# A change to a kernel

A Trainium2 kernel in Tile. Each change is traced through the code before it is run; then its result is given, and at the end why.

## The inputs

From the reference program:

~~~python
D_MODEL = 1024
BATCH = 1
SEQ = 512
DEPTH = 2
N_MIXERS = 2
N_SSD_LAYERS = (DEPTH + 1) // 2
N_HGRN_LAYERS = DEPTH // 2
SSD_EXPAND = 2
SSD_D_INNER = SSD_EXPAND * D_MODEL
SSD_HEAD_DIM = 64
SSD_N_HEADS = SSD_D_INNER // SSD_HEAD_DIM
SSD_N_GROUPS = 4
SSD_HEADS_PER_GROUP = SSD_N_HEADS // SSD_N_GROUPS
SSD_D_STATE = 128
SSD_CONV_WIDTH = 4
SSD_CHUNK = 128
SSD_BC_DIM = SSD_N_GROUPS * SSD_D_STATE
SSD_CONV_DIM = SSD_D_INNER + 2 * SSD_BC_DIM
SSD_IN_DIM = SSD_D_INNER + SSD_CONV_DIM + SSD_N_HEADS
HGRN_EXPAND = 128
HGRN_N_HEADS = D_MODEL // HGRN_EXPAND
HGRN_HEAD_V = D_MODEL // HGRN_N_HEADS
HGRN_CHUNK = 64
HGRN_IN_DIM = 4 * D_MODEL
D_FF = 4 * D_MODEL
PLE_DIM = 256
DEEPNORM_ALPHA = (2.0 * DEPTH) ** 0.25
DEEPNORM_BETA = (8.0 * DEPTH) ** -0.25
LN_EPS = 1e-5
RMS_EPS = 1e-5
kernel_name = "hybrid_ssd_hgrn2_deepnorm_trunk"
~~~

The reference program's inputs, by name, type and shape:

~~~text
x: float32 [1, 512, 1024]
p: float32 [2, 1, 512, 256]
ssd_w_in: float32 [1, 1024, 5152]
ssd_conv_w: float32 [1, 4, 3072]
ssd_conv_b: float32 [1, 3072]
ssd_dt_bias: float32 [1, 32]
ssd_a_log: float32 [1, 32]
ssd_d: float32 [1, 32]
ssd_norm_w: float32 [1, 2048]
ssd_w_out: float32 [1, 2048, 1024]
hgrn_w_in: float32 [1, 1024, 4096]
hgrn_lower_bounds: float32 [1, 1024]
hgrn_norm_w: float32 [1, 128]
hgrn_w_out: float32 [1, 1024, 1024]
ln_g: float32 [2, 2, 1024]
ln_b: float32 [2, 2, 1024]
mlp_w1: float32 [2, 1024, 4096]
mlp_w2: float32 [2, 4096, 1024]
ple_w_proj: float32 [2, 256, 1024]
ple_w_gate: float32 [2, 1024, 1024]
~~~

## The kernel

This version passes the check below. Parts that the changes do not touch are left out, as marked.

~~~python
from contextlib import ExitStack, nullcontext
import numpy as np
import concourse.bass as bass
from concourse import mybir
from concourse._compat import with_exitstack
F32 = mybir.dt.float32
F32R = mybir.dt.float32r
U8 = mybir.dt.uint8
AF = mybir.ActivationFunctionType
ALU = mybir.AluOpType
PSUM = bass.MemoryType.PSUM
P = 128
T = 512
NCH = 4
D = 1024
DI = 2048
NG = 4
FF = 4096
PLE = 256
ALPHA = 4.0 ** 0.25
EPS = 1e-5
LEAD = 100
RAWS = 3
FIRST = 1000
SOON = 40
EARLY = 60
PERIODS = ("TTTTTTTT",) + 3 * ("TTQTQTQTQTQTQTQ",) + ("QQQQQQQ",)
SUMS = (60, 300, 300, 300)
JOBS = "q2 q3 q4 q5 v2 q6 q7 v3 o".split()
FILL = (2.94, 1.15, 1.35, 1.95, 2.22)
VALUE_SUMS = 60
STEPS, PAIR4 = (2.0, 2.0, 1.4, 1.33), (2.65, 1.5, 1.25, 1.33)
AHEAD = 6.0
LAST = 0.78
CONSTS = dict(ident=P, triu=P, eps=1, convw=96, convb=24, dskip=16, snw=16, dtc=2, hlb=8, hnw=1)
@with_exitstack
def trunk(ctx: ExitStack, tc, a):
    nc = tc.nc
    pool = lambda name, bufs, **kw: ctx.enter_context(tc.tile_pool(name=name, bufs=bufs, **kw))
    cpool = pool("consts", 1)
    raws = pool("raws", RAWS)
    whip = pool("whip", 6)
    wlop = pool("wlop", 6)
    b8 = pool("b8", 9)
    accp = pool("accp", 1)
    w4 = pool("w4", 2)
    sm = pool("sm", 2)
    pad = pool("pad", 1)
    psj = pool("psj", 4, space=PSUM)
    pst = pool("pst", 1, space=PSUM)
    psy = pool("psy", 1, space=PSUM)
    psm = pool("psm", 1, space=PSUM)
    uid = [0]
    def nm(s):
        uid[0] += 1
        return f"{s}_{uid[0]}"
    def mk(p, shape, tag, dt=F32, **kw):
        return p.tile(list(shape), dt, tag=tag, name=nm(tag), **kw)
    def f32(t):
        return t.bitcast(F32)
    two = dict(xs=2, sz=2, cv=2, cm=2, cbm=2)
    mlp = dict(r=8, blk=2, sg=2)
    bufs = dict(ssd=dict(two, xs=4, sz=4, y=2, xdt=2, ecs=2, ss=2), mlp0=mlp, hgrn=dict(two, xs=4, sz=4, cv=4, y=2, pv=2, btok=2, sc=2, scb=2, qd=2), mlp1=mlp)
    phase = []
    def begin(name):
        if phase:
            phase[1].__exit__(None, None, None)
            phase.clear()
        phase.append(tc.tile_pool(name=name, bufs=1, reuse_waits="tile"))
        phase.append(phase[0].__enter__())
        phase.reverse()
        phase.append(bufs[name])
    def tmp(tag, shape, dt=F32):
        return mk(phase[0], shape, tag, dt, bufs=phase[2].get(tag, 1))
    def bank(p, tag):
        return mk(p, [P, T], tag)
    def bc(ap, axis, n):
        v = ap.unsqueeze(axis)
        shape = list(v.shape)
        shape[axis] = n
        return v.to_broadcast(shape)
    def unit(src, lead=LEAD, after=None):
        n = src.shape[1]
        with tc.high_priority(offset=lead):
            raw = mk(raws, [P, 1024], "raw")
            nc.sync.dma_start(raw[:, :n], src)
        return split(raw[:, :n], lead, after)
    def split(f, lead=LEAD, after=None):
        n = f.shape[1]
        with tc.high_priority(offset=lead):
            hi = mk(whip, [P, 1024], "whi", F32R)
            nc.scalar.copy(hi[:, :n], f)
            lo = mk(wlop, [P, 1024], "wlo", F32R)
            with behind(after):
                nc.vector.tensor_sub(lo[:, :n], f, f32(hi[:, :n]))
        return hi, lo
    def mm3(out, sh, sl, mh, ml, start, stop, **kw):
        nc.tensor.matmul(out, sh, mh, start=start, stop=False, **kw)
        nc.tensor.matmul(out, sh, ml, start=False, stop=False, **kw)
        return nc.tensor.matmul(out, sl, mh, start=False, stop=stop, **kw)
    class Split:
        def __init__(self, n):
            self.hi = [mk(b8, [P, 4, T], "b8", F32R) for _ in range((n + 3) // 4)]
            self.lo = [mk(b8, [P, 4, T], "b8", F32R) for _ in range((n + 3) // 4)]
        def h(self, k, sl=slice(0, T)):
            return self.hi[k // 4][:, k % 4, sl]
        def l(self, k, sl=slice(0, T)):
            return self.lo[k // 4][:, k % 4, sl]
    def project(src, xs, ps, m=P, tok=slice(0, T)):
        hi, lo = src
        for k in range(8):
            c = slice(k * m, (k + 1) * m)
            mm3(ps[:m, tok], hi[:, c], lo[:, c], xs.h(k, tok), xs.l(k, tok), k == 0, k == 7)
    nc.gpsimd.memset(mk(pad, [P, 16], "pad"), 0.0)
    begin("ssd")
    acc = mk(accp, [P, NCH, D], "acc")
    with tc.high_priority(offset=FIRST):
        zero = nc.const_aps.tensor(0.0, (P, 1), F32)
        ps = bank(psm, "pm")
        for _ in range(4):
            nc.tensor.matmul(ps[:, :256], zero.to_broadcast([P, P]), zero.to_broadcast([P, 256]), start=True, stop=True)
    x_s = Split(8)
    four = [(mk(whip, [P, 2, T], "whi", F32R), mk(wlop, [P, 2, T], "wlo", F32R)) for _ in range(4)]
    with tc.high_priority(offset=FIRST):
        slots = [acc[:, k, :].rearrange("p (a t) -> p a t", a=2) for k in range(4)]
        slots += [mk(w4, [P, 2, T], "ab"[k % 2]) for k in range(4)]
        for k in range(8):
            nc.sync.dma_start(slots[k], a["xw"][k])
            if k == 3:
                dtw = mk(raws, [P, 1024], "raw")
                nc.sync.dma_start(dtw[:, :256], a["wdt"])
        for k in range(8):
            hi, lo = (v[:, k % 2, :] for v in four[k // 2])
            (nc.scalar.copy if k else nc.vector.tensor_copy)(x_s.h(k), slots[k][:, 0, :])
            nc.vector.tensor_sub(x_s.l(k), slots[k][:, 0, :], f32(x_s.h(k)))
            for i in range(0, T, T if k else 256):
                cs = slice(i, i + (T if k else 256))
                nc.scalar.copy(hi[:, cs], slots[k][:, 1, cs])
                nc.vector.tensor_sub(lo[:, cs], slots[k][:, 1, cs], f32(hi[:, cs]))
    cst = mk(cpool, [P, sum(CONSTS.values())], "cst")
    nc.sync.dma_start(cst, a["cst"])
    cols, at = {}, 0
    for name, n in CONSTS.items():
        cols[name] = cst[:, at : at + n]
        at += n
    ident, triu, eps = cols["ident"], cols["triu"], cols["eps"]
    convw = cols["convw"].rearrange("p (i k) -> p i k", k=4)
    convb, dskip, snw, hlb, hnw = (cols[n] for n in ("convb", "dskip", "snw", "hlb", "hnw"))
    dtc = cols["dtc"]
    ones = tmp("cm", [P, P])
    nc.gpsimd.memset(ones, 1.0)
    one = mk(cpool, [P, 1], "one")
    nc.gpsimd.memset(one, 1.0)
    ones_s = mk(cpool, [P, 64], "ones_s")
    nc.gpsimd.memset(ones_s, 1.0 / 512)
    def ln_params(i):
        g = mk(w4, [P, D], "a")
        b = mk(w4, [P, D], "b")
        nc.sync.dma_start(g, a["ln"][2 * i : 2 * i + 1, :].to_broadcast([P, D]))
        nc.sync.dma_start(b, a["ln"][2 * i + 1 : 2 * i + 2, :].to_broadcast([P, D]))
        return g, b
    def layer_norm(i, c, gb, sums=None):
        src = acc[:, c, :]
        mv = mk(sm, [P, 2], "lnmv")
        sd = mk(sm, [P, 1], "lnsd")
        if sums is None:
            st = mk(sm, [P, 2, 6], "lnst")
            for h in range(2):
                nc.vector.bn_stats(st[:, h, :], src[:, h * 512 : (h + 1) * 512])
            nc.vector.bn_aggr(mv, st.rearrange("p a b -> p (a b)"))
            nc.scalar.activation(sd, mv[:, 1:2], AF.Sqrt, bias=eps)
        else:
            sq = mk(sm, [P, 2], "lnsq")
            nc.vector.tensor_scalar(mv[:, 0:1], sums[:, c, 0:1], sums[:, c, 1:2], -1.0 / D, ALU.add, ALU.mult)
            for h in range(2):
                nc.scalar.activation(
                    tmp("cbm" if i == 2 else "sg", [P, T]), src[:, h * 512 : (h + 1) * 512], AF.Square, bias=mv[:, 0:1], accum_out=sq[:, h : h + 1]
                )
            nc.vector.tensor_add(mv[:, 1:2], sq[:, 0:1], sq[:, 1:2])
            nc.scalar.activation(sd, mv[:, 1:2], AF.Sqrt, scale=1.0 / D, bias=eps)
        rs = mk(sm, [P, 1], "lnrs")
        nc.vector.reciprocal(rs, sd)
        shift = ALU.subtract if sums is None else ALU.add
        nc.vector.scalar_tensor_tensor(src, src, mv[:, 0:1], gb[0], shift, ALU.mult)
        nc.vector.scalar_tensor_tensor(src, src, rs, gb[1], ALU.mult, ALU.add)
    turned_last = []
    def behind(ins):
        return tc.issue_after(ins.ins) if ins is not None else nullcontext()
    def transpose_split(src, dst, c, apart, keep=None):
        sl = slice(c * P, (c + 1) * P)
        for q in range(2):
            pt = bank(psm, "pm") if (c == 3 if keep is not None else apart and q) else bank(pst, "pt")
            for j in range(4):
                k = 4 * q + j
                nc.tensor.transpose(pt[:, j * P : (j + 1) * P], src[:, k * P : (k + 1) * P], ident)
            v = pt.rearrange("p (j t) -> p j t", j=4)
            h = dst.hi[q][:, :, sl]
            with tc.high_priority(offset=LEAD if apart or keep is not None else SOON):
# ... lines 199 to 202 left out
            yield
    def out_part(units, n, xs, c, h, first, scale, last=False, sums=None):
        sl = slice(c * P, (c + 1) * P)
        ps = bank(psj, "pj")
        for k in range(n):
            hi, lo = units[k // 2]
            ks = slice((k % 2) * 512, (k % 2 + 1) * 512)
            mm3(ps, xs.h(k, sl), xs.l(k, sl), hi[:, ks], lo[:, ks], k == 0, k == n - 1)
        d = acc[:, c, h * 512 : (h + 1) * 512]
        with tc.high_priority(offset=SOON if last else 0):
            if scale is not None:
                nc.vector.scalar_tensor_tensor(d, ps, scale[:, c : c + 1], d, ALU.mult, ALU.add)
            elif first:
                nc.vector.scalar_tensor_tensor(d, d, ALPHA, ps, ALU.mult, ALU.add)
            elif sums is not None:
                nc.vector.tensor_tensor_reduce(d, ps, d, 1.0, 0.0, ALU.add, ALU.add, sums[:, c, h : h + 1])
            else:
                nc.vector.tensor_add(d, ps, d)
    def out_project(w, xs, first, after=None, turned=None, sums=None, scale=None):
        if after is not None:
            units = [unit(w[i]) for i in range(4)]
            for c in range(NCH):
                for h in range(2):
                    out_part(units[2 * h : 2 * h + 2], 4, xs, c, h, first, scale, True, sums)
                after(c)
                for _ in turned(c):
                    pass
        else:
            for h in range(2):
                units = [unit(w[2 * h + i]) for i in range(2)]
                for c in range(NCH):
                    out_part(units, 4, xs, c, h, first, scale)
    def norm(i, keep=None):
        gb = ln_params(i)
        h_s = Split(8)
        sums = mk(sm, [P, NCH, 2], "lnsum") if i else None
        def chunk(c):
            with tc.high_priority(offset=LEAD if c == 3 and i % 2 == 0 else 0 if c > 1 and i == 1 else SOON):
                layer_norm(i, c, gb, sums)
        return h_s, chunk, lambda c: transpose_split(acc[:, c, :], h_s, c, c == 3 and i % 2 == 0, keep), sums
    def half_blocks(blk, z0, z1, p):
        ks = slice(2 * p, 2 * p + 2)
        a11, a12, a21, a22 = z0[:, :, 256:], z1[:, :, 256:], z0[:, :, :256], z1[:, :, :256]
        def put(name, f):
            hi, lo = blk[name][:, 0, ks, :], blk[name][:, 1, ks, :]
            nc.scalar.copy(hi, f)
            nc.vector.tensor_sub(lo, f, f32(hi))
# ... lines 250 to 259 left out
        put("s4", a12)
    def weight_sums(w, lead, after=None, queue=nc.gpsimd):
        t = [None] * 4
        for i in (2, 1, 3, 0):
            t[i] = [tmp("r", [P, 1024]) for _ in range(2)]
        def load(i, u, src):
            queue.dma_start(t[i][u], src)
        with tc.high_priority(offset=lead):
            for u in range(2):
# ... lines 269 to 281 left out
    def block_product(w, blk, lead, first, after=None, turns=None, sums=None, low=None):
# ... lines 283 to 285 left out
        def product(x, f, name, start, i, j, turns=None):
# ... lines 287 to 290 left out
            for c in range(2):
# ... lines 292 to 301 left out
                with tc.high_priority(offset=SOON if after else 0):
                    if after and f in (w[1][0], t1, t4, w[1][1]):
                        nc.vector.tensor_tensor_reduce(
                            d, ps, d, 1.0, 0.0, ALU.add, ALU.add, sums[:, 2 - 2 * i + c, j : j + 1]
                        )
                    elif (i, j) in seen:
                        nc.vector.tensor_add(d, ps, d)
                    else:
                        nc.vector.scalar_tensor_tensor(d, d, ALPHA, ps, ALU.mult, ALU.add)
            seen.add((i, j))
        p1 = lambda: product("a11", w[0][0], "x", True, 0, 0)
        p2 = lambda: product("a12", w[1][0], "z", True, 0, 0)
# ... lines 314 to 325 left out
    def last_gate(wp, wg, h_s, p_s, kept, turned):
        t3, t1, t2, t4 = (tmp("r", [P, 1024]) for _ in range(4))
        with tc.high_priority(offset=SOON):
            nc.gpsimd.dma_start(t3, wg[4])
            nc.gpsimd.dma_start(t1, wg[4])
            nc.gpsimd.dma_start(t3, wg[5], accum_op=ALU.add)
            nc.gpsimd.dma_start(t1, wg[0], accum_op=ALU.add)
            nc.gpsimd.dma_start(t2, t3)
            nc.gpsimd.dma_start(t2, wg[0], accum_op=ALU.add)
            nc.gpsimd.dma_start(t4, t2)
            nc.gpsimd.dma_start(t4, wg[1], accum_op=ALU.add)
        pairs = [mk(b8, [P, 2, 4, 256], "b8", F32R) for _ in range(2)]
        cells = [mk(b8, [P, 4, T], "b8") for _ in range(3)] + [tmp("blk", [P, 4, T])]
        cell = lambda n: cells[n // 4][:, n % 4, :]
        tok = lambda c: slice(c * P, (c + 1) * P)
        def proj(ps, c, pu, cs=slice(0, T)):
            for k in range(2):
                ks = slice(k * 512 + cs.start, k * 512 + cs.stop)
                mm3(ps[:, cs], p_s[0][:, k, tok(c)], p_s[1][:, k, tok(c)], pu[0][:, ks], pu[1][:, ks], k == 0, k == 1)
        def negated(src):
            with tc.high_priority(offset=LEAD):
                raw = mk(raws, [P, 1024], "raw")
                nc.sync.dma_start(raw, src)
                hi = mk(whip, [P, 1024], "whi", F32R)
                nc.scalar.activation(hi, raw, AF.Copy, scale=-1.0)
                lo = mk(wlop, [P, 1024], "wlo", F32R)
                nc.vector.scalar_tensor_tensor(lo, raw, -1.0, f32(hi), ALU.mult, ALU.subtract)
            return hi, lo
        def direct(i, q):
            return lambda k, u: (h_s.h(2 * q + k, tok(2 * i + u)), h_s.l(2 * q + k, tok(2 * i + u)))
        def summed(n):
            t, ks = pairs[n // 2], 2 * (n % 2)
            return lambda k, u: (t[:, 0, ks + k, tok(u)], t[:, 1, ks + k, tok(u)])
        def part(ps, x, w, u, start, stop=True):
            for k in range(2):
                ks = slice(k * 512, (k + 1) * 512)
                mm3(ps, *x(k, u), w[0][:, ks], w[1][:, ks], start and k == 0, stop and k == 1, skip_group_check=True)
        def rest(ps, c, us, start):
            for k in range(4, 8):
                ks = slice((k % 2) * 512, (k % 2 + 1) * 512)
                hi, lo = us[k // 2 - 2]
                ins = mm3(ps, h_s.h(k, tok(c)), h_s.l(k, tok(c)), hi[:, ks], lo[:, ks], start and k == 4, k == 7, skip_group_check=True)
            return ins
        def final(c, h, g, pp, pin=None):
            sg = tmp("sg", [P, T])
            with behind(pin):
                nc.scalar.activation(sg, g, AF.Sigmoid, scale=-1.0 if h else 1.0)
            for ps, cs in pp:
                if callable(ps):
                    ps = ps()
                nc.vector.tensor_mul(sg[:, cs], ps[:, cs], sg[:, cs])
                fs = slice(h * 512 + cs.start, h * 512 + cs.stop)
                nc.vector.tensor_add(acc[:, c, fs], sg[:, cs], acc[:, c, fs])
                nc.sync.dma_start(a["out"][tok(c), fs], acc[:, c, fs])
# ... lines 380 to 405 left out
        def put(n, f):
            t, ks = pairs[n // 2], slice(2 * (n % 2), 2 * (n % 2) + 2)
            ins = nc.scalar.copy(t[:, 0, ks, :], f)
            nc.vector.tensor_sub(t[:, 1, ks, :], f, f32(t[:, 0, ks, :]))
            return ins
        with tc.high_priority(offset=LEAD):
            nc.vector.tensor_sub(a22, a22, a21)
            nc.vector.tensor_sub(a21, a11, a21)
            put(0, a21)
            nc.vector.scalar_tensor_tensor(a11, a22, -1.0, a11, ALU.mult, ALU.subtract)
            pin = put(1, a11)
            put(2, a22)
            nc.vector.scalar_tensor_tensor(a12, a12, -1.0, a11, ALU.mult, ALU.subtract)
            put(3, a12)
        raw = mk(raws, [P, 1024], "raw")
# ... lines 421 to 457 left out
        part(x[1], summed(3), b22, 1, False, False)
        ins = rest(x[1], 1, us, False)
        def piece(p, tag, cs):
            def make():
                ps = bank(p, tag)
                with behind(ins):
                    proj(ps, 1, pu, cs)
                return ps
            return make, cs
        final(1, 1, x[1], [piece(psj, "pj", slice(0, 256)), piece(psm, "pm", slice(256, 512))])
    def mlp_and_gate(layer, h_s, last):
# ... lines 469 to 471 left out
        def hidden(g):
# ... lines 473 to 477 left out
            for p in range(2):
                tiles = [4 * (2 * g + r) + 2 * p + i for r in range(2) for i in range(2)]
                us = []
                if g == p == 0:
                    for m in tiles[:3]:
                        us.append((unit(w1[m]), bank(psj, "pj")))
                        project(us[-1][0], h_s, us[-1][1], tok=slice(0, 256))
                zs = []
                for r in range(2):
                    z = mk(w4, [P, 2, T], "ab"[r])
                    for i in range(2):
# ... lines 489 to 495 left out
                        if i == 1:
                            nc.scalar.activation(z, z, AF.Square)
                            zs.append(z)
                            if r == 1:
                                half_blocks(blocks[g], *zs, p)
# ... lines 501 to 517 left out
                next(tiles if op == "T" else products)
# ... lines 519 to 523 left out
        def turn(h, c):
            sl = slice(c * P, (c + 1) * P)
            pt = bank(pst, "pt")
            for j in range(4):
                nc.tensor.transpose(pt[:, j * P : (j + 1) * P], acc[:, c, h * 512 + j * P : h * 512 + (j + 1) * P], ident)
            v = pt.rearrange("p (j t) -> p j t", j=4)
            hh = x_n.hi[h][:, :, sl]
            nc.scalar.copy(hh, v)
            nc.scalar.copy(rows[c // 2][:, h, :, c % 2 * P : (c % 2 + 1) * P], v)
            nc.vector.tensor_sub(x_n.lo[h][:, :, sl], v, f32(hh))
        pps = {}
        def proj(c, pu):
            ps = pps[c] = bank(*((psj, "pj") if c > 1 and pps else (psy, "py%d" % (c % 2))))
            sl = slice(c * P, (c + 1) * P)
            for k in range(2):
                ks = slice(k * 512, (k + 1) * 512)
                mm3(ps, p_s[0][:, k, sl], p_s[1][:, k, sl], pu[0][:, ks], pu[1][:, ks], k == 0, k == 1)
        for h in range(2):
            pu = unit(a[f"wp_{layer}"][h])
            gu = [unit(a[f"wg_{layer}"][4 * h + j]) for j in range(4)]
            for c in range(NCH):
# ... lines 545 to 565 left out
                while late:
                    late.pop(0)()
                late.append(lambda h=h, c=c: turn(h, c))
        return x_n, rows, late
    def values4(xs, rows, late):
        w = [[[a["whvg"][4 * j + 2 * i + u] for u in range(2)] for j in range(2)] for i in range(2)]
        t1, t2, t3, t4 = weight_sums(w, VALUE_SUMS)
        a11, a12, a21, a22 = (rows[i][:, j] for i in range(2) for j in range(2))
        res = [[mk(w4, [P, 2, T], "ab"[i]) for i in range(2)] for _ in range(2)]
        def put(f):
            t = mk(b8, [P, 2, 4, 256], "b8", F32R)
            nc.scalar.copy(t[:, 0], f)
            nc.vector.tensor_sub(t[:, 1], f, f32(t[:, 0]))
            return lambda k, c: tuple(t[:, i, k, c * P : (c + 1) * P] for i in range(2))
        def part(i, j):
            sl = lambda c: slice((2 * i + c) * P, (2 * i + c + 1) * P)
            return lambda k, c: (xs.h(4 * j + k, sl(c)), xs.l(4 * j + k, sl(c)))
        def product(x, us, banks, start, drain):
            for c in range(2):
                for k in range(4):
                    hi, lo = us[k // 2]
                    ks = slice(k % 2 * T, (k % 2 + 1) * T)
                    mm3(banks[c], *x(k, c), hi[:, ks], lo[:, ks], start and k == 0, k == 3, skip_group_check=True)
                with tc.high_priority(offset=SOON):
                    drain(c, banks[c])
        def first(i, j):
            return lambda c, ps: nc.scalar.copy(res[j][i][:, c], ps)
        def more(i, j):
            return lambda c, ps: nc.vector.tensor_add(res[j][i][:, c], ps, res[j][i][:, c])
# ... lines 595 to 620 left out
    ps = bank(psj, "pj")
    first = [bank(psy, "py0"), bank(psy, "py1"), bank(psj, "pj"), bank(psj, "pj")]
    for k in range(8):
        if k == 4:
            for i in range(8):
                for c in range(NCH):
                    nc.tensor.matmul(
                        ps[32 * c : 32 * c + 32, :P],
                        dtw[:, 32 * i : 32 * i + 32],
# ... lines 630 to 634 left out
        if k == 0:
            for n, (w, t) in enumerate(((0, x_s.h(k)), (0, x_s.l(k)), (1, x_s.h(k)))):
                for i, out in enumerate(first):
                    nc.tensor.matmul(out, parts[i][w], t, start=n == 0, stop=False)
        else:
            for i, out in enumerate(first):
# ... lines 641 to 643 left out
    dtb, alog = dtc[:, 0:1], dtc[:, 1:2]
    ab = row("xs")
    nc.scalar.activation(ab, pre, AF.Abs, bias=dtb)
    nc.scalar.activation(ab, ab, AF.Exp, scale=-1.0)
    vb = row("sz")
    nc.vector.tensor_scalar(vb, pre, dtb, 0.0, ALU.add, ALU.max)
    up = row("cv")
    nc.vector.tensor_scalar_add(up, ab, 1.0)
    r1 = row("cbm")
    nc.vector.scalar_tensor_tensor(r1, up, -1.0, ab, ALU.add, ALU.subtract)
    ru = row("cbm")
    nc.vector.reciprocal(ru, up)
    nc.vector.tensor_mul(r1, r1, ru)
    nc.scalar.activation(up, up, AF.Ln)
    nc.vector.tensor_sub(up, up, r1)
    dt = row("xdt")
    nc.vector.tensor_add(dt, vb, up)
    ea = mk(cpool, [P, 1], "ea")
    nc.scalar.activation(ea, alog, AF.Exp)
    da = row("xs")
    nc.vector.tensor_scalar(da, dt, ea, -1.0, ALU.mult, ALU.mult)
    cs = row("y")
    nc.vector.tensor_tensor_scan(cs, ones, da, 0.0, ALU.mult, ALU.add)
    csd = a["csd"]
    for c in range(NCH):
        nc.sync.dma_start(csd[:, c * P : (c + 1) * P], cs[32 * c : 32 * c + 32])
    wt = row("sz")
    nc.scalar.activation(wt, cs, AF.Exp, scale=-1.0, bias=cs[:, P - 1 : P])
    nc.vector.tensor_mul(wt, wt, dt)
    def dt_tail():
        pt = bank(pst, "pt")
        for i, src in enumerate((dt, cs, wt)):
            nc.tensor.transpose(pt[:, i * P : (i + 1) * P], src, ident)
        t = mk(cpool, [P, 3, NCH, 32], "toks")
        nc.vector.tensor_copy(t, pt[:, : 3 * P].rearrange("p (i c h) -> p i c h", i=3, c=NCH))
        return t[:, 0], t[:, 2], t[:, 1]
    def conv_silu(ps, i, out):
        cv = tmp("cv", [P, T])
        nc.scalar.activation(cv, ps, AF.Identity, scale=convw[:, i, 3:4], bias=convb[:, i : i + 1])
        for k in range(3):
            d = 3 - k
            nc.vector.scalar_tensor_tensor(cv[:, d:], ps[:, : T - d], convw[:, i, k : k + 1], cv[:, d:], ALU.mult, ALU.add)
        nc.scalar.activation(out, cv, AF.Silu)
    wssd = a["wssd"]
    def projected(i):
        if i < 4:
            return first[i]
        ps = bank(psj, "pj")
        project(unit(wssd[i - 4]), x_s, ps)
        return ps
    def bc_group(g):
        bcm = []
        for which in range(2):
            ps = projected(10 * g + which)
            t = tmp(("bm", "cm")[which], [P, T])
            conv_silu(ps, 16 + 4 * which + g, t)
            bcm.append(t)
        return bcm
    def bc_prep(bcm, first):
        bm, cm = bcm
        pt = bank(psy, "py1") if first else bank(pst, "pt")
        for c in range(3):
            nc.tensor.transpose(pt[:, c * P : (c + 1) * P], bm[:, c * P : (c + 1) * P], ident)
        btok = tmp("btok", [P, 3, P])
        copied = nc.scalar.copy(btok, pt[:, : 3 * P].rearrange("p (c n) -> p c n", c=3))
        pc = bank(psy, "py0")
        for c in range(NCH):
            sl = slice(c * P, (c + 1) * P)
            nc.tensor.matmul(pc[:, sl], bm[:, sl], cm[:, sl], start=True, stop=True)
        cbm = tmp("cbm", [P, T])
        nc.vector.tensor_mul(
            cbm.rearrange("p (c l) -> p c l", c=NCH), pc.rearrange("p (c l) -> p c l", c=NCH), bc(triu, 1, NCH)
        )
        return copied, btok, cbm, cm
    toks = []
    def xz(j):
        ps = projected(10 * (j // 4) + 2 + 2 * (j % 4))
        xs = tmp("xs", [P, T])
        conv_silu(ps, j, xs)
        if j == 1:
            toks.extend(dt_tail())
        ps = projected(10 * (j // 4) + 3 + 2 * (j % 4))
        sz = tmp("sz", [P, T])
        nc.scalar.activation(sz, ps, AF.Silu)
        return xs, sz
    def core(j, xs, sz, y, toks, btok, cbm, cm, ss=None, other=None, decays=None):
        dt_tok, w_tok, cs_tok = toks
        csb = mk(w4, [P, 2, T], "a")
        nc.sync.dma_start(csb, bass.AP(tensor=csd.tensor, offset=csd.offset + 2 * j * T, ap=[[0, P], [T, 2], [1, T]]))
        pt = bank(pst, "pt")
        for c in range(NCH):
            nc.tensor.transpose(pt[:, c * P : (c + 1) * P], xs[:, c * P : (c + 1) * P], ident)
        xdt = tmp("xdt", [P, 8, 64])
        v = pt.rearrange("p (c h q) -> p (c h) q", c=NCH, h=2)
        xdt4 = xdt.rearrange("p (c h) q -> p c h q", c=NCH)
        hs = slice(2 * j, 2 * j + 2)
        ptv = pt.rearrange("p (c h q) -> p c h q", c=NCH, h=2)
        xw = tmp("xw", [P, 3, 2, 64])
        nc.vector.tensor_mul(xw, ptv[:, 0:3], bc(w_tok[:, 0:3, hs], 3, 64))
        nc.vector.tensor_mul(xdt4, ptv, bc(dt_tok[:, :, hs], 3, 64))
        pst_ = bank(psm, "pm")
        for c in range(3):
            nc.tensor.matmul(
                pst_[:, c * P : (c + 1) * P], btok[:, c, :], xw[:, c].rearrange("p h q -> p (h q)"), start=True, stop=True
            )
        cd = mk(sm, [P, 2, NCH], "cd")
        with behind(decays):
            nc.scalar.activation(cd, csb.rearrange("p h (c l) -> p h c l", c=NCH)[:, :, :, P - 1], AF.Exp)
        pv = tmp("pv", [P, 3, 2, 64])
        stv = pst_[:, : 3 * P].rearrange("p (c h q) -> p c h q", c=3, h=2)
        nc.vector.tensor_copy(pv[:, 0], stv[:, 0])
        for c in range(1, 3):
            nc.vector.tensor_mul(pv[:, c], pv[:, c - 1], bc(cd[:, :, c], 2, 64))
            nc.vector.tensor_add(pv[:, c], stv[:, c], pv[:, c])
        m = mk(w4, [P, 2, T], "b")
        for r in range(2):
            for c in range(NCH):
                sl = slice(c * P, (c + 1) * P)
                nc.vector.tensor_scalar(
                    m[:, r, sl], csb[:, r, sl], cs_tok[:, c, 2 * j + r : 2 * j + r + 1], 0.0, ALU.subtract, ALU.min
                )
        nc.scalar.activation(m, m, AF.Exp)
        nc.vector.tensor_mul(m, m, bc(cbm, 1, 2))
        ecs = tmp("ecs", [P, 3 * P])
        for r in range(2):
            rs = slice(64 * r, 64 * r + 64)
            with behind(decays):
                nc.scalar.activation(ecs[rs], csb[rs, r, P:], AF.Exp)
        yds = []
        def diagonal():
            yds.append(bank(psy, "py%d" % (1 - j % 2)))
            for c in range(NCH):
                sl = slice(c * P, (c + 1) * P)
                for r in range(2):
                    mm = nc.tensor.matmul(
                        yds[0][64 * r : 64 * r + 64, sl], xdt[:, 2 * c + r, :], m[:, r, sl], start=True, stop=True
                    )
            return mm
        ri = None
        if other is not None:
            mm = diagonal()
            with behind(mm), tc.high_priority(offset=LEAD):
                for f in other:
                    f()
            with behind(mm):
                ri = None if ss is None else rms_group(ss)
        yo = bank(psm, "pm")
        carried = None
        for c in range(NCH - 1, 0, -1):
            with behind(carried):
                mm = nc.tensor.matmul(
                    yo[:, c * P : (c + 1) * P],
                    pv[:, c - 1].rearrange("p h q -> p (h q)"),
                    cm[:, c * P : (c + 1) * P],
                    start=True,
                    stop=True,
                )
            carried = carried or mm
        nc.vector.tensor_mul(ecs, yo[:, P:], ecs)
        def finish():
            nc.vector.scalar_tensor_tensor(y, xs, dskip[:, j : j + 1], yds[0], ALU.mult, ALU.add)
            nc.vector.tensor_add(y[:, P:], y[:, P:], ecs)
            nc.vector.tensor_mul(y, y, sz)
        return ri, diagonal, finish
    def sq_sum(y, ss):
        sq = tmp("ss" if ss is None else "sq", [P, T])
        nc.scalar.activation(sq, y, AF.Square)
        if ss is None:
            return sq
        nc.vector.tensor_add(ss, ss, sq)
        return ss
    def rms_group(ss):
        pr = bank(pst, "pt")
        for c in range(NCH):
            for r in range(0, P, 64):
                nc.tensor.matmul(
                    pr[r : r + 64, 64 * c : 64 * c + 64], ss[:, c * P + r : c * P + r + 64], ones_s, start=True, stop=True
                )
        ri = mk(sm, [P, NCH], "ri")
        nc.scalar.activation(ri, pr[:, : 64 * NCH].rearrange("p (c n) -> p c n", c=NCH)[:, :, 0], AF.Sqrt, bias=eps)
        nc.vector.reciprocal(ri, ri)
        return ri
    def ssd_out(g, s, ri, *after):
        out_project(a["wso"][4 * g : 4 * g + 4], s, False, *after, scale=ri)
    pend = None
    half = []
    ys = None
    bcm = None
    prep = None
    outs = []
    for j in range(17):
        nbcm = bc_group(j // 4) if j % 4 == 0 and j < 16 else None
        cur = xz(j) if j < 16 else None
        if j == 4:
            nc.sync.dma_start(acc, a["x"])
            for c in range(NCH):
                nc.vector.tensor_scalar(acc[:, c, :], acc[:, c, :], ALPHA, None, ALU.mult)
        if pend is not None:
            i = j - 1
            if i % 4 == 0:
                ys = Split(4)
                ss = None
                copied, *prep = bc_prep(bcm, i == 0)
            y = tmp("y", [P, T])
            due = bool(outs) and (i % 4 == 1 or i == 15) and i != 13
            ri, diagonal, finish = core(i, *pend, y, toks, *prep, outs[0][2] if due else None, [f[0] for f in half] if i % 2 or i >= 14 else None, copied if i < 2 else None)
            half.append((diagonal, i, finish, y))
            for _, n, done, y in half if i % 2 or i >= 14 else ():
                done()
                w = snw[:, n : n + 1]
                nc.scalar.activation(ys.h(n % 4), y, AF.Copy, scale=w)
                nc.vector.scalar_tensor_tensor(ys.l(n % 4), y, w, f32(ys.h(n % 4)), ALU.mult, ALU.subtract)
                ss = sq_sum(y, ss)
            if i % 2 or i >= 14:
                half = []
            if i % 4 == 3:
                outs.append((i // 4, ys, ss))
            if due:
                ssd_out(*outs.pop(0)[:2], ri)
# ... lines 863 to 865 left out
    h_s, *after = norm(0)
    g, s, ss = outs.pop(0)
    ssd_out(g, s, rms_group(ss), *after)
    begin("mlp0")
    x_s, rows, late = mlp_and_gate(0, h_s, False)
    made = {}
    with tc.manual_schedule(engines={mybir.EngineType.PE}):
        values4(x_s, rows, late)
    begin("hgrn")
    lmask = mk(cpool, [P, 8, 32], "lmask", U8)
    lmf = mk(raws, [P, 1024], "raw")[:, :256].rearrange("p (m l) -> p m l", m=8)
    nc.sync.dma_start(lmf, a["lmask"])
    nc.vector.tensor_copy(lmask, lmf)
    scs = [tmp("sc", [P, NCH, P]) for _ in range(2)]
    scbs = [tmp("scb", [P, NCH, 32]) for _ in range(2)]
    for t in scs + scbs:
        nc.gpsimd.memset(t, 0.0)
    lb0 = mk(cpool, [P, 8], "lb0")
    nc.vector.tensor_sub(lb0, hlb, hlb)
# ... lines 885 to 890 left out
    lbc = mk(cpool, [P, 8], "lbc")
    nc.vector.tensor_scalar(lbc, lb, -1.0, 1.0, ALU.mult, ALU.add)
    def vg(i):
        pss = {}
        units = []
        res = [mk(w4, [P, 2, T], "ab"[half]) for half in range(2)]
        for j, c in ((j, c) for j in range(4) for c in range(NCH)):
            if j == len(units):
                units.append(unit(a["whvg"][4 * i + j]))
            if j == 0:
                pss[c] = bank(psj, "pj")
# ... lines 902 to 913 left out
    def qf(h):
        ps = []
        for w in range(2):
            hi, lo = unit(a["whq"][2 * h + w])
            ps.append(bank(psj, "pj"))
            for k in range(8):
                c = slice(k * P, (k + 1) * P)
                mm3(ps[w], hi[:, c], lo[:, c], x_s.h(k), x_s.l(k), k == 0, k == 7)
                yield 0.65
            if w == 0:
                q = tmp("xs", [P, T])
                nc.scalar.copy(q, ps[0])
        f = tmp("sz", [P, T])
        nc.scalar.activation(f, ps[1], AF.Sigmoid)
        nc.scalar.activation(f, f, AF.Identity, scale=lbc[:, h : h + 1], bias=lb[:, h : h + 1])
        kk = tmp("cv", [P, T])
        nc.scalar.activation(kk, ps[1], AF.Sigmoid, scale=-1.0)
        nc.scalar.activation(kk, kk, AF.Copy, scale=lbc[:, h : h + 1])
        made["qf", h] = q, f, kk
    def out0():
        for h in range(2):
            units = [unit(a["who"][2 * h + i]) for i in range(2)]
            for c in range(NCH):
# ... lines 937 to 944 left out
                with tc.high_priority(offset=-SOON):
                    nc.vector.scalar_tensor_tensor(d, d, ALPHA, ps, ALU.mult, ALU.add)
    def background():
        yield from qf(0)
        yield from qf(1)
        for job in JOBS:
            yield from {"v": vg, "q": qf}[job[0]](int(job[1])) if job != "o" else out0()
    bg = background()
    credit = [0.0]
    def need(*key):
        while key not in made:
            next(bg)
        return made[key]
    def fill(n):
        credit[0] += n
        while credit[0] > 0:
            n = next(bg, None)
            if n is None:
                return
            credit[0] -= n
    def blocks32(t):
        return t.rearrange("p (b u) -> p b u", u=32)
    def enter_heads(h0):
        R = range(2)
        q, f, kk = ([need("qf", h0 + r)[n] for r in R] for n in range(3))
        near = [tmp("qd", [P, T // 32, 88]) for r in R]
        qd = [t[:, :, 32:64] for t in near]
        for r in R:
            nc.vector.tensor_mul(qd[r], blocks32(q[r]), blocks32(f[r]))
            nc.scalar.copy(near[r][:, :, :32], blocks32(q[r]))
        made["core", h0] = q, f, kk, near, qd
    def hcore(h0, s, i0):
        R = range(2)
        if h0 == 0:
            enter_heads(0)
        q, f, kk, near, qd = made.pop(("core", h0))
        py = lambda r: bank(psy, "py%d" % r)
        tokens = lambda c, b: (slice(b, b + 32), slice(c * P + b, c * P + b + 32))
        def distant(r, u):
            sv = qd[r].rearrange("p k (s f u) -> p k s f u", f=4, u=u)
            tv = tot[r].rearrange("p (k s f) -> p k s f", k=T // 32, f=4)
            v2 = near[r][:, :, 64:80].rearrange("p k (s t u) -> p k s t u", t=2, u=u)
            v3 = near[r][:, :, 80:].rearrange("p k (s u) -> p k s u", u=u)
            for t in range(2):
                nc.vector.tensor_mul(v2[:, :, :, t], sv[:, :, :, 2 + t], bc(tv[:, :, :, 1 + t], 3, u))
            nc.vector.tensor_mul(v3, v2[:, :, :, 1], bc(tv[:, :, :, 1], 3, u))
# ... lines 991 to 997 left out
        for m in range(5):
# ... lines 999 to 1003 left out
            for r in R:
# ... lines 1005 to 1007 left out
                for c in range(NCH):
                    for b in range(0, P, 32):
# ... lines 1010 to 1012 left out
                        else:
                            at, qs = 224 + n * c, qd[r][:, ts.start + 16 : ts.stop]
                        nc.tensor.matmul(pcs[r][bs, at : at + n], kk[r][:, ts], qs, start=True, stop=True)
            nb = T // (2 * half)
            nt = []
            for r in R:
                kv = kk[r].rearrange("p (b two u) -> p b two u", two=2, u=half)
                tv = tot[r].rearrange("p (b two) -> p b two", two=2)
                nc.vector.tensor_mul(kv[:, :, 0, :], kv[:, :, 0, :], bc(tv[:, :, 1], 2, half))
                if m < 4:
                    old = qd[r].rearrange("p k (s two u) -> p k s two u", two=2, u=half)
                    new = old if m < 3 else q[r].rearrange("p (k s two u) -> p k s two u", k=T // 32, two=2, u=half)
                    ta = tot[r].rearrange("p (k s two) -> p k s two", k=T // 32, two=2)[:, :, :, 0]
                    nc.vector.tensor_mul(new[:, :, :, 1], old[:, :, :, 1], bc(ta, 3, half))
                    if m == 3:
                        nc.scalar.copy(new[:, :, :, 0], old[:, :, :, 0])
                        qd[r] = q[r]
                else:
                    qv = qd[r].rearrange("p (b two u) -> p b two u", two=2, u=half)
                    nc.vector.tensor_mul(qv[:, :, 1, :], qv[:, :, 1, :], bc(tv[:, :, 0], 2, half))
                nt.append(tots[r][:, toff : toff + nb])
                nc.vector.tensor_mul(nt[r], tv[:, :, 0], tv[:, :, 1])
            toff += nb
            tot = nt
            if m == 4:
                far = [t.rearrange("p k l -> p (k l)")[:, : 96 * NCH].rearrange("p (c d u) -> p c d u", c=NCH, u=32) for t in near]
                for r in R:
                    qv, tv = byblock(qd[r]), tot[r].rearrange("p (c b) -> p c b", c=NCH)
                    nc.vector.tensor_mul(far[r][:, :, :2], qv[:, :, 2:], bc(tv[:, :, 1:3], 3, 32))
                    nc.vector.tensor_mul(far[r][:, :, 2], far[r][:, :, 1], bc(tv[:, :, 1], 2, 32))
            for r in R:
                sc, scb, pc = scs[r], scbs[r], pcs[r]
                if m in wide:
                    n = 88 - wide[m]
                    u = half
                    pc = pc[:, : n * NCH].rearrange("p (c l) -> p c l", c=NCH)
                    if m == 0:
                        keep(scb, lmask[:, 0], pc[:, :, :32])
                    pc = pc[:, :, 32 - wide[m] :]
                    m0 = 1 + 3 * (m // 2)
                    keep(scb, lmask[:, m0], pc[:, :, :32])
                    sv = scb.rearrange("p c (s f u) -> p c s f u", f=4, u=u)
                    mv = lmask.rearrange("p m (s f u) -> p m s f u", f=4, u=u)
                    v2 = pc[:, :, 32:48].rearrange("p c (s t u) -> p c s t u", t=2, u=u)
# ... lines 1057 to 1059 left out
                elif m == 4:
                    pc = pc[:, 224:288].rearrange("p (c l) -> p c l", c=NCH)
                    keep(scb[:, :, 16:], lmask[:, 7, 16:], pc)
                    for b in range(0, P, 32):
                        bs = slice(b, b + 32)
                        nc.scalar.copy(sc[bs, :, bs], scb[bs])
            if m not in wide:
                yield FILL[0] * pace[m // 2]
# ... lines 1068 to 1071 left out
        for r in R:
            qv = byblock(qd[r])
            for group in zip(*runs):
                for k, c, b in group:
                    g, at, s0 = row(k, c % 2), first(k) + 32 * ((3 - k) * (c // 2) + b - k - 1), c * P + 32 * k
                    qs = qv[:, c, b] if b == k + 1 else far[r][:, c, 2 if k == 0 and b == 3 else b - 2]
                    nc.tensor.matmul(pcs[r][g : g + 32, at : at + 32], kk[r][:, s0 : s0 + 32], qs, start=True, stop=True)
        nt = []
        for r in R:
            kv, tv = byblock(kk[r]), tot[r].rearrange("p (c b) -> p c b", c=NCH)
            wv = tots[r][:, toff : toff + 2 * NCH].rearrange("p (c b) -> p c b", c=NCH)
            nt.append(tots[r][:, toff + 2 * NCH : toff + 3 * NCH])
            nc.vector.tensor_mul(wv[:, :, 1], tv[:, :, 2], tv[:, :, 3])
            nc.vector.tensor_mul(wv[:, :, 0], tv[:, :, 1], wv[:, :, 1])
# ... lines 1086 to 1090 left out
        def settle(r):
            qv = byblock(qd[r])
            nc.vector.tensor_mul(qv[:, :, 1], qv[:, :, 1], bc(heads[r], 2, 32))
            nc.vector.tensor_mul(qv[:, :, 2:], far[r][:, :, 0::2], bc(bc(heads[r], 2, 2), 3, 32))
            for k in range(3):
                for odd in range(2):
                    g, n = row(k, odd), 96 - 32 * k
                    pc = pcs[r][g : g + 32, first(k) : first(k) + 2 * n].rearrange("p (c l) -> p c l", c=2)
                    nc.scalar.copy(scs[r][32 * k : 32 * k + 32, odd::2, 32 * (k + 1) :], pc)
        yield FILL[0] * pace[3]
        kt = []
        for r in R:
            pt = bank(psm, "pm") if r else bank(pst, "pt")
            for c in range(3):
                nc.tensor.transpose(pt[:, c * P : (c + 1) * P], kk[r][:, c * P : (c + 1) * P], ident)
            kt.append(tmp("btok", [P, 3, P]))
            nc.scalar.copy(kt[r], pt[:, : 3 * P].rearrange("p (c k) -> p c k", c=3))
            settle(1 - r)
            yield FILL[1]
# ... lines 1110 to 1113 left out
        for r in R:
            pss = py(1) if r else bank(pst, "pt")
            for c in range(3):
                nc.tensor.matmul(pss[:, c * P : (c + 1) * P], kt[r][:, c, :], v(c, r), start=True, stop=True)
            sv.append(tmp("pv", [P, 3, P]))
            carried = nc.scalar.copy(sv[r][:, 0], pss[:, 0:P])
            for c in range(1, 3):
                nc.vector.scalar_tensor_tensor(
                    sv[r][:, c], sv[r][:, c - 1], tot[r][:, c : c + 1], pss[:, c * P : (c + 1) * P], ALU.mult, ALU.add
                )
            yield FILL[2]
        if h0 < 6:
            for r in R:
                need("qf", h0 + 2 + r)
            with tc.issue_after(carried.ins):
                enter_heads(h0 + 2)
        os = []
        for r in R:
            po = py(r)
            for c in range(NCH):
                sl = slice(c * P, (c + 1) * P)
                nc.tensor.matmul(po[:, sl], scs[r][:, c, :], v(c, r), start=True, stop=c == 0)
                if c:
                    nc.tensor.matmul(po[:, sl], qd[r][:, sl], sv[r][:, c - 1, :], start=False, stop=True)
            ms = mk(sm, [P, NCH], "hms")
            o = tmp("cbm", [P, NCH, P])
            for c in range(NCH):
                nc.scalar.activation(o[:, c, :], po[:, c * P : (c + 1) * P], AF.Square, accum_out=ms[:, c : c + 1])
# ... lines 1142 to 1144 left out
            for c in range(NCH):
                nc.vector.scalar_tensor_tensor(
                    o[:, c, :], po[:, c * P : (c + 1) * P], ri[:, c : c + 1], sg(c, r), ALU.mult, ALU.mult
                )
            os.append(o)
            yield FILL[3]
        for r in R:
            pt = bank(psm, "pm") if r else bank(pst, "pt")
            for c in range(NCH):
                nc.tensor.transpose(pt[:, c * P : (c + 1) * P], os[r][:, c, :], ident)
# ... lines 1155 to 1175 left out
def _levels():
    i = np.arange(P)
    out = np.zeros((P, 8, 32), np.float32)
    s, l = i[:, None] % 32, i[None, :32]
    out[:, 0, :] = s == l
    for n, u in ((1, 1), (4, 4)):
        for d in range(3):
            out[:, n + d, :] = (s // u == l // u - d - 1) & (s // (4 * u) == l // (4 * u))
    out[:, 7, :] = (s < 16) & (l >= 16)
    return out
def _tiles_m(w):
    k, m = w.shape
    return np.ascontiguousarray(w.reshape(k // P, P, m // P, P).transpose(2, 1, 0, 3)).reshape(m // P, P, k)
def _tiles_g(w):
    k = w.shape[0]
    v = w.reshape(k // 512, 2, 2, P, 2, 512).transpose(0, 4, 1, 3, 2, 5)
    return np.ascontiguousarray(v).reshape(k // 128, P, D)
def _tiles_h(w):
    k = w.shape[0]
    v = w.reshape(k // 256, 2, P, 2, 512).transpose(3, 0, 2, 1, 4)
    return np.ascontiguousarray(v).reshape(k // 128, P, D)
def _tiles_vg(wv, wg):
    v = np.stack([wv, wg]).reshape(2, 4, 2, P, 4, 256).transpose(4, 1, 3, 2, 0, 5)
    return np.ascontiguousarray(v).reshape(16, P, 1024)
def _cols(v):
    return np.ascontiguousarray(v.reshape(-1, P).T)
def _rows(v):
    return np.ascontiguousarray(v.reshape(-1, P, v.shape[1]).transpose(1, 0, 2))
def kernel(**inputs):
# ... lines 1205 to 1223 left out
    dtc = np.tile(np.stack([g["ssd_dt_bias"][0], g["ssd_a_log"][0]], axis=1), (4, 1))
# ... lines 1225 to 1258 left out
    for name, v in arrays.items():
        v = np.ascontiguousarray(v)
        feeds[f"in_{name}"] = v
        args[name] = nc.dram_tensor(f"in_{name}", v.shape, mybir.dt.from_np(v.dtype), kind="ExternalInput").ap()
    args["csd"] = nc.dram_tensor("csd", (32, T), F32).ap()
    args["out"] = nc.dram_tensor("out_0", (T, D), F32, kind="ExternalOutput").ap()
# ... lines 1265 to 1269 left out
~~~

## The check

Each version is built for the chip and then run in the instruction-level simulator with its race detector on. The run must end, and the outputs must be finite and agree with the reference within bounds. A version can fail by a data race, a semaphore race, a deadlock, NaN or inf, wrong values, a read of memory that it has not written, or a refusal by the build. The simulator fills memory that was never written with NaN and refuses most reads of bytes that still belong to an earlier tile. Tile gives a tile its slot at its first write; tiles of one tag take their slots in the order in which the code first writes them, while other ready work may be reordered; a deadlock over slots is found when the kernel is built.

## Change 1, to the kernel above

~~~diff
--- before.py
+++ after.py
@@ -60,7 +60,7 @@
         return t.bitcast(F32)
     two = dict(xs=2, sz=2, cv=2, cm=2, cbm=2)
     mlp = dict(r=8, blk=2, sg=2)
-    bufs = dict(ssd=dict(two, xs=4, sz=4, y=2, xdt=2, ecs=2, ss=2), mlp0=mlp, hgrn=dict(two, xs=4, sz=4, cv=4, y=2, pv=2, btok=2, sc=2, scb=2, qd=2), mlp1=mlp)
+    bufs = dict(ssd=dict(two, xs=1, sz=4, y=2, xdt=2, ecs=2, ss=2), mlp0=mlp, hgrn=dict(two, xs=4, sz=4, cv=4, y=2, pv=2, btok=2, sc=2, scb=2, qd=2), mlp1=mlp)
     phase = []
     def begin(name):
         if phase:
@@ -147,6 +147,8 @@
     convw = cols["convw"].rearrange("p (i k) -> p i k", k=4)
     convb, dskip, snw, hlb, hnw = (cols[n] for n in ("convb", "dskip", "snw", "hlb", "hnw"))
     dtc = cols["dtc"]
+    identr = tmp("identr", [P, P], F32R)
+    nc.vector.tensor_copy(identr, ident)
     ones = tmp("cm", [P, P])
     nc.gpsimd.memset(ones, 1.0)
     one = mk(cpool, [P, 1], "one")
@@ -716,10 +718,17 @@
         )
         return copied, btok, cbm, cm
     toks = []
+    made_by = {}
+    keepalive = []
     def xz(j):
         ps = projected(10 * (j // 4) + 2 + 2 * (j % 4))
-        xs = tmp("xs", [P, T])
-        conv_silu(ps, j, xs)
+        xs0 = mk(phase[0], [P, T + 8], "xsa%d" % (j % 4), F32, bufs=1)
+        conv_silu(ps, j, xs0[:, :T])
+        xs = mk(phase[0], [P, T + 8], "xsa%d" % (j % 4), F32R, bufs=1)
+        mset = nc.gpsimd.memset(f32(xs)[:, T:], 0.0)
+        xs = xs[:, :T]
+        made_by[id(xs)] = mset
+        keepalive.append(xs)
         if j == 1:
             toks.extend(dt_tail())
         ps = projected(10 * (j // 4) + 3 + 2 * (j % 4))
@@ -732,7 +741,8 @@
         nc.sync.dma_start(csb, bass.AP(tensor=csd.tensor, offset=csd.offset + 2 * j * T, ap=[[0, P], [T, 2], [1, T]]))
         pt = bank(pst, "pt")
         for c in range(NCH):
-            nc.tensor.transpose(pt[:, c * P : (c + 1) * P], xs[:, c * P : (c + 1) * P], ident)
+            tr = nc.tensor.transpose(pt[:, c * P : (c + 1) * P].bitcast(F32R), xs[:, c * P : (c + 1) * P], identr)
+            tc.add_manual_dep(tr.ins, made_by[id(xs)].ins.name, mybir.DependencyInfo(mybir.DependencyClass.Sync, mybir.DependencyReason.DATA), reason="xs")
         xdt = tmp("xdt", [P, 8, 64])
         v = pt.rearrange("p (c h q) -> p (c h) q", c=NCH, h=2)
         xdt4 = xdt.rearrange("p (c h) q -> p c h q", c=NCH)
@@ -801,7 +811,7 @@
             carried = carried or mm
         nc.vector.tensor_mul(ecs, yo[:, P:], ecs)
         def finish():
-            nc.vector.scalar_tensor_tensor(y, xs, dskip[:, j : j + 1], yds[0], ALU.mult, ALU.add)
+            nc.vector.scalar_tensor_tensor(y, f32(xs), dskip[:, j : j + 1], yds[0], ALU.mult, ALU.add)
             nc.vector.tensor_add(y[:, P:], y[:, P:], ecs)
             nc.vector.tensor_mul(y, y, sz)
         return ri, diagonal, finish
~~~

### Trace

1. The diff, hunk by hunk.
 - `bufs` for phase `ssd`: tag `xs` goes from 4 slots to 1.
 - Constants: a new tile `identr`, [128, 128] F32R, filled by `nc.vector.tensor_copy(identr, ident)`.
 - `xz`: `tmp("xs", [P, T])` becomes two tiles, `xs0` (F32) and `xs` (F32R), each [128, 520], both of tag `xsa{j%4}` with `bufs=1`. `conv_silu` writes `xs0[:, :T]`; a GpSimd memset writes columns 512..519 of `xs`. `made_by` and `keepalive` record the memset and the sliced view.
 - `core`: the four transposes of `xs` use `identr`, write `pt` through an F32R view, and get a manual dependency on the memset.
 - `finish`: the vector read becomes `f32(xs)`.

2. Tag `xs` with one slot. The printed users left in this phase are `ab = row("xs")` and `da = row("xs")`. Does `da` wait on something that itself needs `da`? `ab` is read by `nc.scalar.activation(ab, ab, AF.Exp, scale=-1.0)`, then by `tensor_scalar_add(up, ab, 1.0)`, and last by `scalar_tensor_tensor(r1, up, -1.0, ab, ...)`. All of these come before `dt`, and `da` is first written after `dt`. The release of `ab` therefore depends only on earlier work, and one slot suffices. The body of `row` is in the lines left out; only its calls are used here.

3. Space. Four [128, 520] slots take 4 × 2080 = 8320 bytes per partition, where four [128, 512] slots took 8192. `identr` adds 512, and the single slot for the `row` tiles adds its own small size. The growth is small and the total cannot be formed from the printed lines, so no sum is made.

4. `identr`. Who writes it before the first transpose? `tensor_copy(identr, ident)` writes all 128 columns. `ident` is the first 128 columns of `cst`, loaded by `nc.sync.dma_start(cst, a["cst"])`. The transposes read the tile `identr` under that same name, so the read follows a write that is tracked. Values 0 and 1 survive the F32R conversion.

5. Operands of the new transposes. The input is F32R [128, 128], the identity is F32R [128, 128], and the output is a 4-byte view of a PSUM bank. The Trainium skill's PSUM page says that a transpose writes the input dtype uncast, which agrees with `.bitcast(F32R)` on the output. The four outputs fill 4 × 512 = 2048 bytes, one bank. The memset goes to SBUF, which GpSimd may write.

6. Slots of `xsa`, first trip j = 0. `xs0` takes the only slot of `xsa0` at its first write, the Silu at the end of `conv_silu(ps, j, xs0[:, :T])`. Its only printed accessor is that write, so it can be released once the Silu is done. `xs`, the second tile of the same tag, takes the slot at its first write, `nc.gpsimd.memset(f32(xs)[:, T:], 0.0)`. Nothing here waits in a circle: the memset waits for the Silu, and the Silu waits for no later tile.

7. Middle trip j = 4. `xs0` needs `xsa0` again, so the `xs` of j = 0 must be finished. At iteration j = 2, i = 1, the loop over `half` runs `done()` for n = 0 and n = 1, and that holds the last reads of those two `xs` views. All of this is written before iteration 4. At j = 15, `xsa3` was last used by j = 11, whose finish runs at i = 11, iteration 12. Distance four is kept, so no slot deadlock appears.

8. The lookup `made_by[id(xs)]`. Could the id belong to another object? `xs = xs[:, :T]` is the object returned, carried in `cur` and then `pend`, and passed by `*pend`. `keepalive` holds it, so the id is not reused. The lookup finds the memset of the same j.

9. Now the bytes the transposes read. They read `xs[:, c * P : (c + 1) * P]` for c = 0..3, that is columns 0..511 of the second tile. Which instruction writes columns 0..511 of the second tile? The only write under the name `xs` is the memset on `T:`, columns 512..519, 32 bytes per partition. The Silu wrote columns 0..511 of `xs0`, another tile. No copy from `xs0` to `xs` is in the diff. The design counts on both tiles having the same address, so that the Silu's bytes remain underneath.

10. Are those bytes acceptable to the check? After the memset the slot belongs to `xs`, but columns 0..511 were last written on behalf of `xs0`, and `xs` has never written them. The check states that most reads of bytes which still belong to an earlier tile are refused. For j = 0 such a read is that of `f32(xs)` on VectorE in `finish`, which runs for n = 0 at i = 1, iteration j = 2. It happens for each of the 16 trips, on every schedule, since no instruction of `xs` ever fills these columns.

11. Could ordering make the finding a race instead? The Silu is the accessor of `xs0`; the memset takes over the slot after its release; the manual dependency of class `Sync` ties each transpose to the memset. The chain Silu, memset, transpose is ordered as intended. `finish` reads `f32(xs)` on VectorE, without a manual dependency, but it also reads `yds[0]`, which comes from matmuls on `xdt`, which comes from `pt`. That read is ordered through the transposes. So the order looks sound and the physical data would be the Silu's; what is missing is ownership of the bytes. An ordering edge does not make columns 0..511 written by `xs`.

12. Could the build refuse first? An F32R operand whose bytes were produced through an F32 tile may meet a builder check on how F32R operands are produced, or a dependency tracker may object to an unwritten read. The Trainium skill does not say, and no printed line shows such a check. `x_s` and `four` are written through F32R views, so the passing code does not settle it. This remains a lesser possibility.

13. Neighbours of the added instructions. The memset on GpSimd has no consumer through its own columns; only the manual edge uses it. The vector copy into `identr` comes after the `cst` load and touches nothing else. Neither adds a hazard.

14. Weighing. Slots, operands, lookup and order close. The read of columns 0..511 of `xs` does not: those bytes carry the earlier tile `xs0`, on every schedule. The forecast is that the simulator refuses this read as data of another tile; a build refusal over F32R production is second.

Verdict before the run: it reads memory that it has not written, or goes out of bounds (chance of passing: 6 in 100).

### Result

The version read memory that it had not written, or went out of bounds.

~~~text
RuntimeError: Attempt to read data for sbuf tensor xsa0_47_358 (id: 46) accessed memory that's potentially conflicting with
  - xsa0_45_351 (line 58, id: 44)
~~~

## Trying a fix

Step 9 found this fault and step 10 its refusal: `xsa0_47_358` (id 44's successor, id 46) is the F32R `xs`, whose first 512 columns nothing writes; `xsa0_45_351` (id 44) is `xs0`, which the Silu wrote. The repair here gives the transposes F32R operands that own written values, and `finish` a tile that the Silu writes in full.

~~~diff
--- before.py
+++ after.py
@@ -719,15 +719,8 @@
         return copied, btok, cbm, cm
     toks = []
-    made_by = {}
-    keepalive = []
     def xz(j):
         ps = projected(10 * (j // 4) + 2 + 2 * (j % 4))
-        xs0 = mk(phase[0], [P, T + 8], "xsa%d" % (j % 4), F32, bufs=1)
-        conv_silu(ps, j, xs0[:, :T])
-        xs = mk(phase[0], [P, T + 8], "xsa%d" % (j % 4), F32R, bufs=1)
-        mset = nc.gpsimd.memset(f32(xs)[:, T:], 0.0)
-        xs = xs[:, :T]
-        made_by[id(xs)] = mset
-        keepalive.append(xs)
+        xs = mk(phase[0], [P, T], "xsa%d" % (j % 4), F32, bufs=1)
+        conv_silu(ps, j, xs)
         if j == 1:
             toks.extend(dt_tail())
@@ -740,8 +733,10 @@
         csb = mk(w4, [P, 2, T], "a")
         nc.sync.dma_start(csb, bass.AP(tensor=csd.tensor, offset=csd.offset + 2 * j * T, ap=[[0, P], [T, 2], [1, T]]))
+        xhi, xlo = split(xs)
         pt = bank(pst, "pt")
         for c in range(NCH):
-            tr = nc.tensor.transpose(pt[:, c * P : (c + 1) * P].bitcast(F32R), xs[:, c * P : (c + 1) * P], identr)
-            tc.add_manual_dep(tr.ins, made_by[id(xs)].ins.name, mybir.DependencyInfo(mybir.DependencyClass.Sync, mybir.DependencyReason.DATA), reason="xs")
+            sl = slice(c * P, (c + 1) * P)
+            nc.tensor.matmul(pt[:, sl], xhi[:, sl], identr, start=True, stop=False)
+            nc.tensor.matmul(pt[:, sl], xlo[:, sl], identr, start=False, stop=True)
         xdt = tmp("xdt", [P, 8, 64])
         v = pt.rearrange("p (c h q) -> p (c h) q", c=NCH, h=2)
@@ -812,5 +807,5 @@
         nc.vector.tensor_mul(ecs, yo[:, P:], ecs)
         def finish():
-            nc.vector.scalar_tensor_tensor(y, f32(xs), dskip[:, j : j + 1], yds[0], ALU.mult, ALU.add)
+            nc.vector.scalar_tensor_tensor(y, xs, dskip[:, j : j + 1], yds[0], ALU.mult, ALU.add)
             nc.vector.tensor_add(y[:, P:], y[:, P:], ecs)
             nc.vector.tensor_mul(y, y, sz)
~~~

One F32 tile per trip is written by the Silu and read under its own name. `split` fills both F32R operands, and two matmuls against `identr` add their transposes, keeping the low part. The operands use existing `whi` and `wlo` slots, so SBUF does not grow. Their earlier holders are consumed by matmuls written before `core`, so no circle appears. The main risks are a different schedule exposing an ordering fault in omitted lines, or a second fault in the one-slot `xs` rows. Chance of passing: 80 in 100.

The patched version passed the check.

The run confirms that the read is no longer refused and the outputs stay within bounds; it was not run on a chip. The patch cures the fault: the F32 tile `xs` that `split` and `finish` read is written in full by the Silu under its own name first, and so are the columns of the split's F32R tiles that the matmuls in `core` read, under those tiles' own names. It gives up the transpose mode, the second tile over the Silu's bytes and its manual dependency, doubles four TensorE instructions per trip to eight matmuls, and adds one ScalarE copy and one VectorE subtraction per trip. `xs=1` and `identr` stay.

## Why change 1 failed

The check's own rule decides the case: most reads of bytes that still belong to an earlier tile are refused, and a tile's first write gives it the slot without filling the columns that it leaves out. Before the change one tile `xs` was written in full by the Silu and read by the transposes and by `finish` under the same name, so ownership and data went together.

On a chip likely only the checker objects (not run): the memset leaves columns 0..511 alone, it takes the slot after the Silu, and the manual dependency puts the transposes behind it, so the Silu's bytes would be there.

The trace in hindsight. The forecast was right. Steps 9 and 10 decided it. The recounts hold: 32 bytes per partition for the memset, 8320 against 8192 bytes for the slots, 16 trips, and a reuse distance of four trips per tag. The result settles step 12's doubt for this version: the build did not refuse it, and the simulator stopped at the read. Step 2 leaned on the left-out body of `row` and said so; the patched version keeps `xs=1` and passes, which agrees with its finding that one slot suffices.

To carry over. When a change makes a new tile that is meant to take over the bytes of an earlier tile in the same slot, for instance to view them under another dtype, check which columns the new tile itself writes before they are read; a dependency edge orders the read but does not pass on ownership of the bytes.
